# A change to a kernel

A Trainium2 kernel in raw Bass. Each change is traced through the code before it is run; then its result is given, and at the end why.

## The inputs

From the reference program:

~~~python
D_MODEL = 1024
BATCH = 1
SEQ = 256
DEPTH = 2
GRID_W = 64
CTX_LEN = 256
HEAD_DIM = 64
N_Q_HEADS = 12
N_KV_HEADS = 4
Q_PER_KV = N_Q_HEADS // N_KV_HEADS
ATTN_WIDTH = N_Q_HEADS * HEAD_DIM
KV_WIDTH = N_KV_HEADS * HEAD_DIM
N_FOURIER_GROUPS = 4
FOURIER_GROUP_DIM = 64
FOURIER_WIDTH = N_FOURIER_GROUPS * FOURIER_GROUP_DIM
MIX_WIDTH = ATTN_WIDTH + FOURIER_WIDTH
EVEN_IN_WIDTH = ATTN_WIDTH + 2 * KV_WIDTH + FOURIER_WIDTH
EVEN_SPLITS = (ATTN_WIDTH, ATTN_WIDTH + KV_WIDTH, ATTN_WIDTH + 2 * KV_WIDTH)
CONV_WIDTH = D_MODEL
CONV_K = 3
D_FF = 2816
N_EXPERTS = 8
TOP_K = 2
D_EXPERT = 3584
Q_BLOCK = 128
ROPE_THETA = 10000.0
ROPE_AXIS_DIM = HEAD_DIM // 2
NORM_EPS = 1e-6
N_EVEN = (DEPTH + 1) // 2
N_ODD = DEPTH // 2
kernel_name = 'hybrid_fourier_gqa_shortconv_moe_dit'
_drawn_inputs = setup_inputs
def setup_inputs(seed: int = 0) -> dict:
    key = jax.random.key(seed)
    ks = jax.random.split(key, 21)
    D = D_MODEL
    f32 = jnp.float32
    return {
        'x': jax.random.normal(ks[0], (BATCH, SEQ, D), f32),
        'c': jax.random.normal(ks[1], (BATCH, D), f32),
        'ctx': jax.random.normal(ks[2], (BATCH, CTX_LEN, D), f32),
        'c_ctx': jax.random.normal(ks[3], (D,), f32),
        'ada_w': _normal(ks[4], (DEPTH, D, 6 * D), D),
        'ada_b': 0.02 * jax.random.normal(ks[5], (DEPTH, 6 * D), f32),
        'norm_w': 1.0 + 0.05 * jax.random.normal(ks[6], (DEPTH, 4, D), f32),
        'e_w_in': _normal(ks[7], (N_EVEN, D, EVEN_IN_WIDTH), D),
        'e_q_gain': 1.0 + 0.05 * jax.random.normal(ks[8], (N_EVEN, HEAD_DIM), f32),
        'e_k_gain': 1.0 + 0.05 * jax.random.normal(ks[9], (N_EVEN, HEAD_DIM), f32),
        'e_w_out': _normal(ks[10], (N_EVEN, MIX_WIDTH, D), MIX_WIDTH),
        'e_ffn_gate': _normal(ks[11], (N_EVEN, D, D_FF), D),
        'e_ffn_up': _normal(ks[12], (N_EVEN, D, D_FF), D),
        'e_ffn_down': _normal(ks[13], (N_EVEN, D_FF, D), D_FF),
        'o_w_in': _normal(ks[14], (N_ODD, D, 3 * CONV_WIDTH), D),
        'o_conv_w': _normal(ks[15], (N_ODD, CONV_K, CONV_WIDTH), CONV_K),
        'o_w_out': _normal(ks[16], (N_ODD, CONV_WIDTH, D), CONV_WIDTH),
        'o_router': _normal(ks[17], (N_ODD, D, N_EXPERTS), D),
        'o_exp_gate': _normal(ks[18], (N_ODD, N_EXPERTS, D, D_EXPERT), D),
        'o_exp_up': _normal(ks[19], (N_ODD, N_EXPERTS, D, D_EXPERT), D),
        'o_exp_down': _normal(ks[20], (N_ODD, N_EXPERTS, D_EXPERT, D), D_EXPERT),
    }
def setup_inputs(seed=0):
    import zlib
    import numpy as np
    out = dict(_drawn_inputs(seed))
    spreads = {}
    factors = {'e_q_gain': 3.7, 'e_k_gain': 2.891}
    for name, (base, spread) in spreads.items():
        noise = np.random.default_rng([zlib.crc32(name.encode()), seed]).standard_normal(out[name].shape)
        drawn = base * np.exp(spread * noise) if base else spread * noise
        out[name] = jnp.asarray(drawn.astype(out[name].dtype))
    for name, factor in factors.items():
        out[name] = (out[name] * factor).astype(out[name].dtype)
    return out
~~~

## The kernel

This version passes the check below. Parts that the changes do not touch are left out, as marked.

~~~python
from contextlib import ExitStack
import numpy as np
import concourse.bass as bass
from concourse import mybir
P = 128
D = 1024
KD = D // P
SEQ = 256
TB = SEQ // P
CTX = 256
NKB = (SEQ + CTX) // P
HD = 64
# ... lines 13 to 19 left out
E = 8
DE = 3584
NFE = DE // P
EPS = 1e-6
SCALE = HD ** -0.5
RING = 7
UNIT = 4096
BANK = 512
PART = 256
WIDTHS = (64, 96, 128, 144, 160, 192, 256)
WIDE = 2
TURN_AFTER = NFE // 4 - 1
BLOCKS = {64: [(0, 64)], 96: [(0, 64), (64, 32)], 128: [(0, 128)], 144: [(0, 128), (128, 32)],
# ... lines 33 to 53 left out
    order += [("owout", j) for j in range(2)]
    return order
ORDER = stream_order()
AT = {what: n for n, what in enumerate(ORDER)}
BASE = len(ORDER)
GU_UNITS = NFE // 2
PER_EXPERT = GU_UNITS + NFE // 4
# ... lines 61 to 66 stand in the diff
LAYOUTS = [(0, 64), (0, 128), (64, 32), (128, 32), (128, 64), (128, 128)]
def build(nc, stream, x_in, ctx_in, vecs, consts, rope, dft, gains, ada_b, norm_w, late, out):
    ctx = ExitStack()
    with ctx:
        def sb(name, shape, dt=F32):
            return ctx.enter_context(nc.sbuf_tensor(name, shape, dt))
        def sem(name):
            return ctx.enter_context(nc.semaphore(name))
        ring = sb("ring", [P, RING, UNIT])
        x = sb("x", [P, TB, D])
        hT = sb("hT", [P, KD, SEQ])
# ... lines 78 to 95 left out
        ps = ctx.enter_context(nc.psum_tensor("ps", [P, 8, BANK], F32))
# ... lines 97 to 105 left out
        mixT = hT
# ... lines 107 to 121 left out
        gated_e = hT[:, 0:4, :].rearrange("p (r k) t -> p r k t", r=2)
# ... lines 123 to 133 left out
        ramp, before, beats = acc[:, 5632:5889], acc[:, 5889:6017], acc[:, 4720:4848]
        iota, iota1 = ramp[:, 0:SEQ], ramp[:, 1:SEQ + 1]
        duel = acc[:, 2048:2304].rearrange("p (b e h f) -> p b e h f", b=TB, e=E, h=2)
        router_s = acc[:, 4848:4912].rearrange("p (k e) -> p k e", e=E)
        shift_r = acc[:, 4912:4976].rearrange("p (e k) -> p e k", e=E)
        shift_sum, shift_logit = acc[:, 4976:4984], acc[:, 4984:4992]
        junk = hTe[:, :, :].rearrange("p k t -> p (k t)").rearrange("p (b d) -> p b d", b=TB)
        def small(a, n, w):
# ... lines 142 to 149 stand in the diff
        silu_ok, mod_sums, mod_ok = sem("silu_ok"), sem("mod_sums"), sem("mod_ok")
        dchain, achain, pchain = sem("dve_chain"), sem("act_chain"), sem("pool_chain")
        root, xn_ok, xT_ok, x_ok = sem("root"), sem("xn_ok"), sem("xT_ok"), sem("x_ok")
        hT_act, hT_dve, raw_act, raw_dve = sem("hT_act"), sem("hT_dve"), sem("raw_act"), sem("raw_dve")
        proj, square, ssum, qk_root = sem("proj"), sem("square"), sem("ssum"), sem("qk_root")
        head_ok, v_ok = sem("head_ok"), sem("v_ok")
        kT_ps, kT_ok, fA_ps, fA_ok, qT_ps, qT_ok, f_ps, f_ok = (
            sem(n) for n in ("kT_ps", "kT_ok", "fA_ps", "fA_ok", "qT_ps", "qT_ok", "f_ps", "f_ok"))
        score, negmax, prob, probT_ps, probT_ok, pv, o_ok = (
            sem(n) for n in ("score", "negmax", "prob", "probT_ps", "probT_ok", "pv", "o_ok"))
        y_ps, norm_p, mod_rows, mod_part_ok = (
            sem(n) for n in ("y_ps", "norm_p", "mod_rows", "mod_part_ok"))
        red_ps, red_ok, rows_ok, ada_acc = sem("red_ps"), sem("red_ok"), sem("rows_ok"), sem("ada_acc")
        gu_ps, silu_out, a_ok = sem("gu_ps"), sem("silu_out"), sem("a_ok")
        c_out, z_ok, conv_ps = sem("c_out"), sem("z_ok"), sem("conv_ps")
        logit_ps, exp_in, exp_out, chosen_ok, rank_ps, width_ok = (
            sem(n) for n in ("logit_ps", "exp_in", "exp_out", "chosen_ok", "rank_ps", "width_ok"))
        sel_ok, gather_ps, hTe_act, hTe_dve = (
            sem(n) for n in ("sel_ok", "gather_ps", "hTe_act", "hTe_dve"))
        e_ps, e_silu, e_a, eT_ps, eT_ok, selT_ok, ye_ps, ye_act, ye_dve, comb_ps, comb_ok = (
            sem(n) for n in ("e_ps", "e_silu", "e_a", "eT_ps", "eT_ok", "selT_ok", "ye_ps", "ye_act", "ye_dve",
                             "comb_ps", "comb_ok"))
        table_empty, entries_ok, table_s, rows_out_s, lists_in, token_at_ok, rows_back = (
            sem(n) for n in ("table_empty", "entries_ok", "table_s", "rows_out", "lists_in", "token_at_ok", "rows_back"))
        stored = sem("stored")
        router_ok, shift_ps, rows_free, hTe_wide, y_sq = (
            sem(n) for n in ("router_ok", "shift_ps", "rows_free", "hTe_wide", "y_sq"))
        def slot(what):
# ... lines 178 to 184 stand in the diff
            c = 4 * (TB * norm + b)
            return stat[:, c:c + 1], stat[:, c + 1:c + 2], stat[:, c + 2:c + 3]
        def post_stat(norm, b):
            c = 40 + 3 * (TB * norm + b)
            return stat[:, c:c + 1], stat[:, c + 1:c + 2], stat[:, c + 2:c + 3]
        def part_stat(kind, post, b):
            c = 64 + 2 * (6 * kind + TB * post + b)
# ... lines 192 to 197 left out
            c = sum(HEADS[:blk])
            return hstat[:, i, c:c + HEADS[blk]]
        def y_bank(b):
            return ps[:, 4 + 2 * b:6 + 2 * b, :]
        block = ctx.enter_context(nc.Block())
        @block.sync
        def _(sp):
# ... lines 205 to 221 stand in the diff
            wait_landed(pool, ("mod", 2))
            pool.dma_start(rope_t.rearrange("p w c b n -> p (w c b n)"), rope).then_inc(tables_in, 16)
            pool.dma_start(gain_t.rearrange("p w c n -> p (w c n)"), gains.to_broadcast([P, 256])).then_inc(tables_in, 16)
            pool.wait_ge(pchain, 1)
            pool.dma_start(acc[0:1, 0:4096], ada_b[0:1, 2048:6144]).then_inc(bias_in, 16)
            wait_landed(pool, ("mod", 3))
# ... lines 228 to 259 left out
            def load_list(o):
                s0, n = LAYOUTS[o]
                for r in range(P // n):
                    pool.dma_start(slot_list[n * r:n * (r + 1), o * E:(o + 1) * E, :].rearrange("p e w -> p (e w)"),
                                   by_slot[s0:s0 + n, :]).then_inc(lists_in, 16)
# ... lines 265 to 287 left out
        def _(act):
            links = [0]
            def link(ins):
                links[0] += 1
                ins.then_inc(achain, 1)
                act.wait_ge(achain, links[0])
# ... lines 294 to 301 left out
            for b in range(TB):
                rms(x[:, b, :], xn[:, b, :], pre_stat(0, b), D)
            act.wait_ge(xT_ok, TB)
            for j in range(4):
                act.activation(hT[:, 2 * j:2 * j + 2, :].rearrange("p k t -> p (k t)"), ps[:, j, :],
# ... lines 307 to 318 left out
            for b in range(TB):
                rms(ctx_x[:, b, :], acc[:, 4096 + D * b:4096 + D * (b + 1)], pre_stat(1, b), D)
# ... lines 321 to 328 left out
            for blk in range(8):
# ... lines 330 to 338 left out
                elif blk >= 6:
# ... lines 340 to 381 left out
            def squares_x(post, pre, b):
                st, part = pre_stat(pre, b), part_stat(1, post, b)
# ... lines 384 to 389 left out
            def root_x(post, pre, b):
                st, part = pre_stat(pre, b), part_stat(1, post, b)
                act.wait_ge(achain, links[0])
                act.activation(st[1], st[0], ACT.Sqrt, bias=part[1], scale=1.0 / D).then_inc(root, 1)
            def post_pre(post, pre):
                for b in range(TB):
# ... lines 396 to 401 left out
                    for k in range(KD // 2):
                        act.activation(hT[:, k, b * P:(b + 1) * P], ps[:, 4 + 2 * b, k * P:(k + 1) * P],
# ... lines 404 to 415 left out
            for b in range(TB):
# ... lines 417 to 419 left out
                act.activation(hT[:, 0:KD // 2, b * P:(b + 1) * P],
# ... lines 421 to 440 left out
            with act.Fori(0, E) as e:
                act.reg_alu(which, widths, 7, ALU.bitwise_and)
                act.reg_alu(widths, widths, 3, ALU.logical_shift_right)
                def take_turned(u):
                    act.wait_ge(eT_ps, e * GU_UNITS + u + 1)
                    act.activation(aT_e[:, u, :, :].rearrange("p b n -> p (b n)"), ps[:, 6 + u % 2, :],
                                   ACT.Copy).then_inc(eT_ok, 1)
                def silu_units(wide):
                    for u in range(GU_UNITS):
                        act.wait_ge(e_ps, e * GU_UNITS + u + 1)
# ... lines 451 to 454 left out
                    if wide:
                        act.sem_inc(eT_ok, GU_UNITS)
                    else:
                        take_turned(GU_UNITS - 1)
# ... lines 459 to 483 left out
        def _(dve):
            links = [0]
            def link(ins):
                links[0] += 1
                ins.then_inc(dchain, 1)
                dve.wait_ge(dchain, links[0])
# ... lines 490 to 492 left out
            def norm_rows(src, dst, st):
# ... lines 494 to 496 left out
                dve.tensor_scalar(dst, src, st[2], None, ALU.mult).then_inc(xn_ok, 1)
            dve.wait_ge(x_in_s, 16)
            for b in range(TB):
                norm_rows(x[:, b, :], xn[:, b, :], pre_stat(0, b))
            dve.wait_ge(small_in, 32)
            def shift_scale(h):
# ... lines 503 to 505 left out
                link(dve.tensor_tensor(mods0[:, :, ks, :], ps[:, 6, 0:32].rearrange("p (s k v) -> p s k v", s=2, v=2)[:, :, ks, :],
                                       b0.unsqueeze(3).to_broadcast([P, 2, KD // 2, 2]), ALU.add))
                for v in range(2):
                    dve.tensor_copy(ab[:, v, 1, ks], mods0[:, 0, ks, v])
                    last = dve.scalar_tensor_tensor(out=ab[:, v, 0, ks], in0=mods0[:, 1, ks, v], scalar=1.0,
                                                    in1=vec[:, V_G + ks.start:V_G + ks.stop], op0=ALU.add, op1=ALU.mult)
                    if v == 0:
                        link(last)
                        dve.wait_ge(raw_act, 4)
                        for k in range(ks.start, ks.stop):
                            dve.tensor_scalar(hT[:, k, :], hT[:, k, :], ab[:, 0, 0, k:k + 1], ab[:, 0, 1, k:k + 1],
                                              ALU.mult, ALU.add).then_inc(hT_dve, 1)
# ... lines 518 to 520 left out
            for b in range(TB):
                norm_rows(ctx_x[:, b, :], ctx_x[:, b, :], pre_stat(1, b))
# ... lines 523 to 527 left out
            def ada_unit(layer, s, h, parts=range(4), cols=slice(0, D)):
# ... lines 529 to 534 left out
                for k in parts:
                    last = dve.scalar_tensor_tensor(out=dst, in0=slot(what)[:, k * D:(k + 1) * D][:, cols],
                                                    scalar=silu_c[:, 4 * h + k, 0:1], in1=dst,
                                                    op0=ALU.mult, op1=ALU.add)
# ... lines 539 to 544 left out
                dve.wait_ge(used[n % RING], n // RING + 1)
                dve.sem_inc(ada_acc, 1)
            def head_block(blk):
# ... lines 548 to 555 left out
                dve.tensor_reduce(hcols(0, blk), heads, AX, ALU.add).then_inc(ssum, 1)
                dve.wait_ge(qk_root, blk + 1)
                link(dve.reciprocal(hcols(2, blk), hcols(1, blk)))
                link(dve.tensor_tensor(heads, ps[:, blk, 0:nh * HD].rearrange("p (h d) -> p h d", d=HD),
                                       hcols(2, blk).unsqueeze(2).to_broadcast([P, nh, HD]), ALU.mult))
                if 2 <= blk < NKB:
                    dve.tensor_tensor(heads, heads, gain_t[:, 1, 0:1, :].to_broadcast([P, nh, HD]),
                                      ALU.mult).then_inc(head_ok, 1)
                    return
                b = blk % 2
                dve.tensor_tensor(roped[:, 0:nh * HD].rearrange("p (h d) -> p h d", d=HD), heads,
                                  rope_t[:, w, 0, b:b + 1, :].to_broadcast([P, nh, HD]), ALU.mult)
                for a in range(2):
# ... lines 569 to 571 left out
                    last = dve.tensor_tensor(to, part, tab.unsqueeze(1).to_broadcast([P, nh, 2, 16]), ALU.mult)
                link(last)
                dve.tensor_tensor(dst, roped[:, 0:nh * HD], rotated[:, 0:nh * HD], ALU.add).then_inc(head_ok, 1)
                dve.wait_ge(head_ok, blk + 1)
            dve.wait_ge(tables_in, 64)
            for w in range(2):
                for c in range(2):
                    last = dve.tensor_tensor(rope_t[:, w, c, :, :], rope_t[:, w, c, :, :],
                                             gain_t[:, w, c:c + 1, :].to_broadcast([P, TB, HD]), ALU.mult)
# ... lines 581 to 586 left out
            for n in range(TB * NQ + 6):
# ... lines 588 to 597 left out
                if 0 <= m < TB * NQ:
                    dve.wait_ge(prob, m + 1)
                    link(dve.reciprocal(att[:, 2, m:m + 1], att[:, 1, m:m + 1]))
                    dve.tensor_scalar(probs[:, m % 4, :], probs[:, m % 4, :], att[:, 2, m:m + 1], None,
                                      ALU.mult).then_inc(norm_p, 1)
# ... lines 603 to 607 left out
            def gate_half(i, bank):
                half = gg[:, i // 2, (i % 2) * BANK:(i % 2 + 1) * BANK]
                dve.tensor_tensor(half, half, ps[:, bank, :], ALU.mult).then_inc(red_ok, 1)
            def rows_out(bank):
                dve.tensor_copy(red_rows, ps[:, bank, :]).then_inc(rows_ok, 1)
            def factors(pre, bank, g):
                def blocks(a):
                    return a.rearrange("p (r m) -> p r m", m=4)
                src = ps[:, bank, 0:16].rearrange("p (m r) -> p r m", r=4)
                dve.tensor_copy(blocks(ab[:, pre, 1, :]), src[:, 0:2, :])
                dve.scalar_tensor_tensor(out=blocks(ab[:, pre, 0, :]), in0=src[:, 2:4, :], scalar=1.0,
                                         in1=blocks(vec[:, V_G + KD * g:V_G + KD * (g + 1)]), op0=ALU.add,
                                         op1=ALU.mult).then_inc(red_ok, 1)
# ... lines 621 to 632 left out
            def add_y(post, b):
                st = post_stat(post, b)
                for h in range(2):
                    dve.wait_ge(y_sq, 2 * (TB * post + b) + h + 1)
                    cols = slice(h * BANK, (h + 1) * BANK)
                    dve.tensor_tensor(xn[:, b, cols], y_bank(b)[:, h, :], gg[:, post % 2, cols], ALU.mult)
# ... lines 639 to 641 left out
                for h in range(2):
                    cols = slice(h * BANK, (h + 1) * BANK)
                    dve.scalar_tensor_tensor(out=x[:, b, cols], in0=xn[:, b, cols], scalar=st[2], in1=x[:, b, cols],
                                             op0=ALU.mult, op1=ALU.add).then_inc(x_ok, 1)
            def post_pre(post, pre, last_factors=None):
                for b in range(TB):
                    add_y(post, b)
                    norm_rows(x[:, b, :], xn[:, b, :], pre_stat(pre, b))
# ... lines 650 to 652 left out
                    for k in range(KD // 2, KD):
                        dve.tensor_scalar(hT[:, k, b * P:(b + 1) * P], ps[:, 5 + 2 * b, (k % 4) * P:(k % 4 + 1) * P],
                                          ab[:, pre, 0, k:k + 1], ab[:, pre, 1, k:k + 1], ALU.mult,
                                          ALU.add).then_inc(hT_dve, 1)
# ... lines 657 to 660 left out
            for j in range(NF):
                dve.wait_ge(silu_out, j + 1)
                dve.tensor_tensor(aT[:, j * SEQ:(j + 1) * SEQ], gated[:, j % 4, :], ps[:, j % 4, SEQ:2 * SEQ],
                                  ALU.mult).then_inc(a_ok, 1)
# ... lines 665 to 676 left out
            for j in range(KD):
                r = j % 2
                dve.wait_ge(c_out, j + 1)
                link(dve.tensor_tensor(conv_in[:, r, 1:SEQ + 1], conv_c[:, r, :], ps[:, 2 * r + 1, 0:SEQ], ALU.mult))
                link(dve.tensor_scalar(conv_s[:, r, :], conv_in[:, r, 0:SEQ], vec[:, V_CONV + j:V_CONV + j + 1],
                                       None, ALU.mult))
                for t in (1, 2):
                    c = V_CONV + KD * t + j
                    link(dve.scalar_tensor_tensor(out=conv_s[:, r, :], in0=conv_in[:, r, t:t + SEQ],
                                                  scalar=vec[:, c:c + 1], in1=conv_s[:, r, :], op0=ALU.mult,
                                                  op1=ALU.add))
                dve.tensor_tensor(aT[:, j * SEQ:(j + 1) * SEQ], conv_s[:, r, :], ps[:, 2 * r, 0:SEQ],
                                  ALU.mult).then_inc(z_ok, 1)
# ... lines 690 to 703 left out
            dve.tensor_tensor(router_s, router, ab[:, 4, 0, :].unsqueeze(2).to_broadcast([P, KD, E]), ALU.mult)
            link(dve.tensor_tensor(shift_r, router.rearrange("p k e -> p e k"),
                                   ab[:, 4, 1, :].unsqueeze(1).to_broadcast([P, E, KD]), ALU.mult))
            dve.tensor_reduce(shift_sum, shift_r, AX, ALU.add).then_inc(router_ok, 1)
            for b in range(TB):
                add_y(2, b)
                if b == 0:
                    dve.wait_ge(shift_ps, 1)
                    dve.tensor_copy(shift_logit, ps[:, 1, 0:E])
                dve.wait_ge(xT_ok, 4 * TB + b + 1)
# ... lines 714 to 722 stand in the diff
            dve.tensor_tensor(duel[:, :, :, 0, :], others, selves, ALU.is_ge)
            link(dve.tensor_tensor(duel[:, :, :, 1, :], others, selves, ALU.is_gt))
            both = duel.rearrange("p b e h f -> p b (e h f)")
            link(dve.tensor_tensor(both, both, beats.unsqueeze(1).to_broadcast([P, TB, 2 * E * E]), ALU.mult))
            link(dve.tensor_reduce(rank, duel.rearrange("p b e h f -> p b e (h f)"), AX, ALU.add))
            dve.tensor_scalar(chosen, rank, 2.0, None, ALU.is_lt).then_inc(chosen_ok, 1)
            dve.tensor_scalar(first, rank, 0.0, None, ALU.is_equal)
            link(dve.tensor_scalar(second, rank, 1.0, None, ALU.is_equal))
            link(dve.tensor_tensor(rank, second, logit, ALU.mult))
            dve.tensor_reduce(rt[:, 1, :], rank, AX, ALU.add)
            link(dve.tensor_reduce(rt[:, 0, :], logit, AX, ALU.max))
            dve.tensor_tensor(rt[:, 3, :], rt[:, 1, :], rt[:, 0, :], ALU.subtract).then_inc(exp_in, 1)
            dve.wait_ge(rank_ps, 1)
            link(dve.scalar_tensor_tensor(out=slot_of, in0=ps[:, 1, 0:TB * E].rearrange("p (b e) -> p b e", b=TB),
                                          scalar=1.0, in1=chosen, op0=ALU.add, op1=ALU.mult))
# ... lines 738 to 745 left out
            link(dve.tensor_scalar(wsum, count, float(WIDTHS[0]), None, ALU.is_gt))
            for w in WIDTHS[1:-1]:
                link(dve.scalar_tensor_tensor(out=wsum, in0=count, scalar=float(w), in1=wsum, op0=ALU.is_gt, op1=ALU.add))
            link(dve.tensor_tensor(wsum, wsum, pow8, ALU.mult))
            link(dve.tensor_reduce(hstat[0:1, 1, 0:1], wsum, AX, ALU.add))
            dve.tensor_copy(widths_at[:, :], hstat[0:1, 1, 0:1]).then_inc(width_ok, 1)
            def take_gather(count):
                for k in range(KD // 2, KD):
                    if k % 2 == 0:
                        dve.wait_ge(gather_ps, count + k // 2 + 1)
                    dve.tensor_scalar(hTe[:, k, :], ps[:, k // 2, (k % 2) * SEQ:(k % 2 + 1) * SEQ],
                                      ab[:, 4, 0, k:k + 1], ab[:, 4, 1, k:k + 1], ALU.mult,
                                      ALU.add).then_inc(hTe_dve, 1)
            for k in range(KD // 2, KD):
                if k % 2 == 0:
                    dve.wait_ge(gather_ps, k // 2 + 1)
                dve.tensor_scalar(hTe[:, k, 0:P], ps[:, k // 2, (k % 2) * SEQ:(k % 2) * SEQ + P],
                                  ab[:, 4, 0, k:k + 1], ab[:, 4, 1, k:k + 1], ALU.mult, ALU.add).then_inc(hTe_dve, 1)
            dve.wait_ge(exp_out, 1)
            link(dve.tensor_scalar(rt[:, 5, :], rt[:, 4, :], 1.0, None, ALU.add))
            link(dve.reciprocal(rt[:, 6, :], rt[:, 5, :]))
            link(dve.tensor_tensor(rt[:, 7, :], rt[:, 4, :], rt[:, 6, :], ALU.mult))
# ... lines 768 to 770 left out
            link(dve.scalar_tensor_tensor(out=logit, in0=slot_of, scalar=float(E),
                                          in1=expert_ids.unsqueeze(1).to_broadcast([P, TB, E]),
                                          op0=ALU.mult, op1=ALU.add))
            link(dve.tensor_tensor(first, first, logit, ALU.mult))
            link(dve.tensor_tensor(second, second, logit, ALU.mult))
            at = row_of.rearrange("p (b j) -> p b j", j=2)
            link(dve.tensor_reduce(at[:, :, 0], first, AX, ALU.add))
            link(dve.tensor_reduce(at[:, :, 1], second, AX, ALU.add))
# ... lines 779 to 783 left out
            def weigh(e):
                dve.reg_alu(which, widths, 7, ALU.bitwise_and)
                dve.reg_alu(widths, widths, 3, ALU.logical_shift_right)
                dve.reg_alu(wide, which, WIDE, ALU.is_ge)
                dve.reg_alu(list0, wide, E, ALU.mult)
                dve.reg_alu(wide, which, WIDTHS.index(160), ALU.is_ge)
                dve.reg_alu(list1, which, wide, ALU.subtract)
                dve.reg_alu(wide, which, WIDE, ALU.is_lt)
                dve.reg_alu(list1, list1, wide, ALU.add)
                dve.reg_alu(list1, list1, E, ALU.mult)
                dve.reg_alu(list0, list0, e, ALU.add)
                dve.reg_alu(list1, list1, e, ALU.add)
                dve.wait_ge(lists_in, 16 * sum(P // n for _, n in LAYOUTS))
                for b, r in enumerate((list0, list1)):
                    at = bass.ds(dve.snap(r, min_val=0, max_val=len(LAYOUTS) * E - 1), 1)
                    last = dve.tensor_scalar(selT[:, b, :], iota, slot_list[:, at, 0], slot_list[:, at, 1],
                                             ALU.is_equal, ALU.mult)
                last.then_inc(selT_ok, 1)
            with dve.Fori(0, E) as e:
                for u in range(GU_UNITS):
                    dve.wait_ge(e_silu, e * GU_UNITS + u + 1)
# ... lines 805 to 812 stand in the diff
                with dve.If(e < E - 1):
                    take_gather(e * 4 + 4)
                for i in range(4):
                    dve.wait_ge(comb_ps, e * 4 + i + 1)
                    part = y_sum[:, i // 2, (i % 2) * BANK:(i % 2 + 1) * BANK]
                    dve.tensor_tensor(part, part, ps[:, 4 + i, :], ALU.add).then_inc(comb_ok, 1)
            for b in range(TB):
# ... lines 820 to 823 left out
                link(dve.scalar_tensor_tensor(out=xn[:, b, :], in0=y_sum[:, b, :], scalar=st[2],
                                              in1=gg[:, 1, :], op0=ALU.mult, op1=ALU.mult))
                dve.tensor_tensor(x[:, b, :], x[:, b, :], xn[:, b, :], ALU.add).then_inc(x_ok, 1)
        @block.tensor
        def _(pe):
# ... lines 829 to 838 left out
            def mod_products(n):
# ... lines 840 to 842 left out
                for half in range(2):
                    for r in range(4):
                        last = pe.matmul(ps[32 * r:32 * r + 2, 4 + n % 2, :], silu_c[:, 2 * r + half, :],
                                         w[:, 2 * r + half, :], start=(half == 0), stop=(half == 1))
# ... lines 847 to 857 left out
            def project_in(blk, ks):
                unit = ("win", 0 if blk < 4 else 1 if blk < 6 else 2)
                lhs, lhs_ok = (hTc, hT_act) if blk in (2, 3) else (hT, hT_dve)
# ... lines 861 to 915 left out
            def scores(n):
                i, b = n // 4, (n // 2) % 2
                for half in range(2):
                    keys = slice(half * SEQ, (half + 1) * SEQ)
                    for a in range(2):
# ... lines 921 to 923 left out
                        if half:
# ... lines 925 to 1007 left out
            def wait_hT(pre, b, k):
                half = KD // 2
                pe.wait_ge(hT_act if k < half else hT_dve, KD + KD * (pre - 2) + half * b + k % half + 1)
# ... lines 1011 to 1048 left out
            def gu_products(j, t0, t1, before=None):
                w = slot(("gu", j // 2)).rearrange("p (f g k n) -> p f g k n", f=2, g=2, k=KD)
                for g in range(2):
                    for k in range(KD):
                        last = pe.matmul(ps[:, j % 4, g * SEQ + t0:g * SEQ + t1], w[:, j % 2, g, k, :],
                                         hT[:, k, t0:t1], start=(k == 0), stop=(k == KD - 1))
# ... lines 1055 to 1090 left out
            def conv_products(i, t0, t1):
# ... lines 1092 to 1094 left out
                for k in range(KD):
                    last = pe.matmul(ps[:, bank, c + t0:c + t1], w[:, i % 4, k, :], hT[:, k, t0:t1],
# ... lines 1097 to 1111 left out
            for i in range(3 * KD):
# ... lines 1113 to 1120 left out
                elif i == 3:
# ... lines 1122 to 1131 left out
                pe.wait_ge(red_ok, 10)
                columns(0)
            def shift_of_router():
                pe.wait_ge(router_ok, 1)
                pe.matmul(ps[:, 1, 0:E], ones, shift_sum, start=True, stop=True).then_inc(shift_ps, 1)
            project([("owout", 0), ("owout", 1)], 4, KD, lambda k: aT[:, k * SEQ:(k + 1) * SEQ], 4,
                    {(0, KD - 2): gates_conv, (1, 0): columns_conv, (1, KD - 3): shift_of_router}, z_ok)
# ... lines 1139 to 1144 stand in the diff
                    last = pe.matmul(ps[:, 0, b * E:(b + 1) * E], hT[:, k, b * P:(b + 1) * P], router_s[:, k, :],
                                     start=(k == 0), stop=(k == KD - 1))
                    if (b, k) == (0, 0):
                        used_up(last, ("owout", 1))
                last.then_inc(logit_ps, 1)
            pe.wait_ge(chosen_ok, 1)
            pe.wait_ge(late_in, 32)
            pe.matmul(ps[:, 1, 0:E], before, chosen[:, 0, :], start=True, stop=True)
            pe.matmul(ps[:, 1, E:2 * E], before, chosen[:, 1, :], start=True, stop=False)
            pe.matmul(ps[:, 1, E:2 * E], ones, chosen[:, 0, :], start=False, stop=True)
            pe.matmul(ps[0:1, 4, 0:E], ones[:, 0:1], chosen[:, 0, :], start=True, stop=False)
# ... lines 1156 to 1165 left out
                return last
            def turn_expert(e):
                pe.wait_ge(rows_back, e * 32 + 32)
                pe.wait_ge(e_a, e * GU_UNITS + GU_UNITS)
                for j in range(4):
                    for i in range(2):
                        for b in range(TB):
# ... lines 1173 to 1182 stand in the diff
            on_pe, program = {pe.engine}, nc.cur_bb.parent
            widths, which, at = (pe.alloc_register(f"pe_{n}") for n in ("widths", "which", "expert"))
            def next_width():
                pe.reg_alu(which, widths, 7, ALU.bitwise_and)
                pe.reg_alu(widths, widths, 3, ALU.logical_shift_right)
            def enter_arm(name):
                for i, width in enumerate(WIDTHS[:-1]):
                    pe.br_eq(which, i, on_true=f"arm{width}", on_false=f"{name}_not{width}")
                    nc.switch_bb(f"{name}_not{width}")
                pe.addr_align(256, offset=255, max_nops=0)
                pe.br(f"arm{WIDTHS[-1]}")
            def is_wide(width):
                return WIDTHS.index(width) >= WIDE
            def wide_steps(width):
                return [(b, g, k) for b in range(2) for g in range(2) for k in range(KD)] if is_wide(width) else []
            def done_before(width, u):
                if not is_wide(width) and any(n == 32 for _, n in BLOCKS[width]):
                    return [] if u % 2 else [u - 2, u - 1] if u else []
                return [u - 1] if u else []
            def turn(e, width, u):
                pe.wait_ge(e_a, e * GU_UNITS + u + 1)
                if u >= 2:
                    pe.wait_ge(eT_ok, e * GU_UNITS + u - 1)
                for b, (s0, n) in enumerate(BLOCKS[width]):
# ... lines 1207 to 1209 left out
                        last = pe.transpose(ps[:, 6 + u % 2, b * 256 + c * P:b * 256 + (c + 1) * P],
                                            aT_e[:, u, b, c * P:(c + 1) * P], ident)
                last.then_inc(eT_ps, 1)
            def gate_up(e, width):
                for u in range(GU_UNITS):
                    landed_of(e, u)
                    if u >= 2:
# ... lines 1217 to 1234 stand in the diff
                                to = ps[n * r:n * (r + 1), bank, :]
                                if tiles > 1:
                                    w = w.rearrange("p (g c n) -> p g c n", g=2, c=2)[:, :, r % 2, :]
                                    to = to.rearrange("p (g c n) -> p g c n", g=2, c=2)[:, :, 0, :]
# ... lines 1239 to 1244 stand in the diff
                        pe.wait_ge(comb_ok, e * 4 + 4)
                    if u and not is_wide(width):
                        turn(e, width, u - 1)
            def down(e, width):
                done, count = done_before(width, GU_UNITS), 0
                blocks = list(enumerate(BLOCKS[width]))
                final = NFE // 4 - 1
                for d in range(NFE // 4):
                    s = landed_of(e, GU_UNITS + d)
                    pe.wait_ge(e_a if is_wide(width) else eT_ok, e * GU_UNITS + 2 * d + 2)
# ... lines 1255 to 1260 stand in the diff
                            pe.wait_ge(eT_ok, (e + 1) * GU_UNITS)
# ... lines 1262 to 1267 stand in the diff
                                a_T = aT_e[:, u, b, c:c + n]
                                if is_wide(width):
                                    a_T = aT_e[:, j // 2, j % 2, s0:s0 + n]
                                for half in (h,) if tiles == 1 else (0, 1):
                                    r = half * (tiles // 2) + f % (tiles // 2) if tiles > 1 else 0
                                    last = pe.matmul(ps[n * r:n * (r + 1), 4 + bank, :], a_T,
                                                     w[:, f, half * BANK:(half + 1) * BANK],
# ... lines 1275 to 1280 stand in the diff
                        if d < final and b == len(blocks) - 1:
                            last.then_inc(used[s], 1)
                        if d == 0 and b == 0 and not is_wide(width):
                            turn(e, width, GU_UNITS - 1)
                    if d == TURN_AFTER:
                        with pe.If(e < E - 1):
                            turn_expert(e)
                if is_wide(width):
                    pe.sem_inc(eT_ps, GU_UNITS)
            def combine(e, width):
# ... lines 1291 to 1293 left out
                blocks = BLOCKS[width]
                for b, (s0, n) in enumerate(blocks):
                    for i in range(4):
                        t, h = i // 2, i % 2
                        rows, y0 = (slice(0, P), h * BANK) if n == P else (slice(64 * h, 64 * (h + 1)), 0)
                        last = pe.matmul(ps[:, 4 + i, :], selT[rows, b, t * P:(t + 1) * P],
                                         y_slot[rows, b, y0:y0 + BANK], start=(b == 0), stop=(b == len(blocks) - 1))
                        if b == 0 and i == 0:
                            last.then_inc(used[(BASE + PER_EXPERT - 1) % RING], 1)
                        elif b == len(blocks) - 1 and i:
# ... lines 1304 to 1308 left out
            for i, width in enumerate(WIDTHS[:-1]):
                pe.br_eq(which, i, on_true=f"first{width}", on_false=f"first_not{width}")
                nc.switch_bb(f"first_not{width}")
            pe.br(f"first{WIDTHS[-1]}")
            def enter_first(width):
                with nc.body(f"first{width}", parent=program, valid_engines=on_pe):
                    if is_wide(width):
                        pe.wait_ge(sel_ok, 2)
                        pe.wait_ge(hTe_act, 4)
                        pe.wait_ge(hTe_dve, 4)
                        gather(slice(P, SEQ)).then_inc(rows_free, 1)
# ... lines 1320 to 1335 stand in the diff
                    combine(e, width)
                    pe.reg_alu(at, at, 1, ALU.add)
# ... lines 1338 to 1344 stand in the diff
    import concourse.bacc as bacc
    from concourse.bass_utils import run_bass_kernel_spmd
    a = {k: np.ascontiguousarray(v) for k, v in inputs.items()}
    f32 = np.float32
    stream = np.empty((UNITS, P, UNIT), f32)
    ada_w = a["ada_w"].reshape(2, KD, P, 6, D)
# ... lines 1351 to 1359 left out
    o_in = a["o_w_in"][0].reshape(KD, P, 3, KD, P).transpose(1, 3, 2, 0, 4).reshape(P, 6, UNIT)
    for n, (kind, *j) in enumerate(ORDER):
        if kind == "mod":
            half = ada_w[0, :, :, j[0] // 2, (j[0] % 2) * BANK:(j[0] % 2 + 1) * BANK]
            stream[n] = half.transpose(1, 0, 2).reshape(P, UNIT)
        elif kind == "win":
            stream[n] = w_in[:, BANK * j[0]:BANK * (j[0] + 1)].reshape(KD, P, BANK).transpose(1, 0, 2).reshape(P, UNIT)
        elif kind in ("ada0", "ada1"):
            layer = int(kind[3])
            s = j[0] + 2 * (layer == 0)
            stream[n] = ada_w[layer, 4 * j[1]:4 * j[1] + 4, :, s, :].transpose(1, 0, 2).reshape(P, UNIT)
        elif kind == "wout":
            stream[n] = rows(w_out, j[0])
        elif kind == "gu":
            stream[n] = gate_up(a["e_ffn_gate"][0], a["e_ffn_up"][0], j[0]).transpose(2, 3, 0, 1, 4).reshape(P, UNIT)
        elif kind == "down":
            r = rows(a["e_ffn_down"][0], j[0])
            stream[n, :, :r.shape[1]] = r
            stream[n, :, r.shape[1]:] = 0
        elif kind == "owin":
            stream[n] = o_in[:, j[0]]
        else:
            stream[n] = rows(a["o_w_out"][0], j[0])
    for e in range(E):
        for j in range(GU_UNITS):
            gu = gate_up(a["o_exp_gate"][0, e], a["o_exp_up"][0, e], j)
            stream[BASE + e * PER_EXPERT + j] = gu.transpose(2, 1, 0, 3, 4).reshape(P, UNIT)
        for j in range(NFE // 4):
            stream[BASE + e * PER_EXPERT + GU_UNITS + j] = rows(a["o_exp_down"][0, e], j)
# ... lines 1389 to 1419 left out
    arrays = {
        "stream": stream, "x_in": a["x"][0], "ctx_in": a["ctx"][0], "vecs": vecs, "consts": consts,
# ... lines 1422 to 1431 left out
~~~

## The check

Each version is built for the chip and then run in the instruction-level simulator with its race detector on. The run must end, and the outputs must be finite and agree with the reference within bounds. A version can fail by a data race, a semaphore race, a deadlock, NaN or inf, wrong values, a read of memory that it has not written, or a refusal by the build. The simulator fills memory that was never written with NaN and refuses most reads of bytes that still belong to an earlier tile. The race detector takes semaphore waits and drains, with what follows from them, as order. Queue order serves between TensorE's matmuls and transposes, except in the row-tile case below; on another engine it does not order a compute instruction's write after an earlier compute instruction's read, whatever the distance. It also counts as data races, when nothing orders them, two engines on one PSUM bank and 32-partition quadrant, reads included; two matmuls from different row tiles of one tiling mode into one bank and quadrant; and two Pool instructions in which different Q7 cores both read or both write the same 16 partitions, the cores being counted from each operand's start partition. A wait on an engine's compute instruction covers its earlier compute instructions. Most reads of SBUF or PSUM bytes last written under another tensor's name are refused, padding included.

## Change 1, to the kernel above

~~~diff
--- before.py
+++ after.py
@@ -61,6 +61,9 @@
 UNITS = BASE + E * PER_EXPERT
 assert PER_EXPERT % RING == 0 and len(WIDTHS) <= 8
 LAPS = PER_EXPERT // RING
+HALF = UNIT // 2
+def base_units(s):
+    return (BASE - s + RING - 1) // RING
 V_C, V_B0, V_G, V_CONV, V_ROUTER, V_END = 0, 16, 32, 64, 88, 152
 C_ID, C_ONE, C_REV, C_PICK, C_ROWS, C_POW, C_EXP, C_TOK, C_END = 0, 128, 256, 264, 266, 270, 278, 286, 288
 EMPTY = 65536.0
@@ -142,8 +145,9 @@
             return acc[:, 6024 + a:6024 + a + 2 * n].rearrange("p (b e) -> p b e", b=TB)[:, :, 0:w]
         logit, rank, first, second, chosen = (small(16 * i, 8, 8) for i in range(5))
         slot_of = small(80, 8, 8)
-        landed = [sem(f"landed{s}") for s in range(RING)]
+        landed = [[sem(f"landed{s}_{h}") for h in range(2)] for s in range(RING)]
         used = [sem(f"used{s}") for s in range(RING)]
+        first_used = [sem(f"first_used{s}") for s in range(RING)]
         small_in, x_in_s, ctx_in_s, tables_in = sem("small_in"), sem("x_in"), sem("ctx_in"), sem("tables_in")
         rows_in, bias_in, late_in = sem("rows_in"), sem("bias_in"), sem("late_in")
         acc_zero, tables_ok, psum_zero, eps_ok = sem("acc_zero"), sem("tables_ok"), sem("psum_zero"), sem("eps_ok")
@@ -178,7 +182,8 @@
             return ring[:, AT[what] % RING, :]
         def wait_landed(eng, what):
             n = AT[what]
-            eng.wait_ge(landed[n % RING], 16 * (n // RING + 1))
+            for h in range(2):
+                eng.wait_ge(landed[n % RING][h], 16 * (n // RING + 1))
         def used_up(ins, what):
             ins.then_inc(used[AT[what] % RING], 1)
         def pre_stat(norm, b):
@@ -205,17 +210,40 @@
             sp.dma_start(vec[:, :], vecs).then_inc(small_in, 16)
             sp.dma_start(cst[:, :], consts).then_inc(small_in, 16)
             sp.dma_start(x[:, :, :], x_in.rearrange("(b p) d -> p b d", p=P)).then_inc(x_in_s, 16)
+            def load(n, s, h):
+                sp.dma_start(ring[:, s, h * HALF:(h + 1) * HALF],
+                             stream[n, :, h * HALF:(h + 1) * HALF]).then_inc(landed[s][h], 16)
             for s in range(RING):
                 if s == AT["mod", 1]:
                     sp.dma_start(ctx_x, ctx_in.rearrange("(b p) d -> p b d", p=P)).then_inc(ctx_in_s, 16)
-                sp.dma_start(ring[:, s, :], stream[s, :, :]).then_inc(landed[s], 16)
-            with sp.Fori(1, UNITS // RING) as lap:
+                for h in range(2):
+                    load(s, s, h)
+            with sp.Fori(1, BASE // RING + 1) as lap:
                 for s in range(RING):
                     sp.wait_ge(used[s], lap)
-                    sp.dma_start(ring[:, s, :], stream[lap * RING + s, :, :]).then_inc(landed[s], 16)
+                    for h in range(2):
+                        load(lap * RING + s, s, h)
+            lap = BASE // RING + 1
+            for s in range(RING):
+                if (lap - 1) * RING + s < BASE:
+                    sp.wait_ge(used[s], lap)
+                else:
+                    sp.wait_ge(first_used[s], 1)
+                load(lap * RING + s, s, 0)
+                sp.wait_ge(used[s], lap)
+                load(lap * RING + s, s, 1)
+            with sp.Fori(BASE // RING + 2, UNITS // RING) as lap:
+                for s in range(RING):
+                    sp.wait_ge(first_used[s], lap - base_units(s))
+                    load(lap * RING + s, s, 0)
+                    sp.wait_ge(used[s], lap)
+                    load(lap * RING + s, s, 1)
+            lap = UNITS // RING
             for s in range(UNITS % RING):
-                sp.wait_ge(used[s], UNITS // RING)
-                sp.dma_start(ring[:, s, :], stream[UNITS - UNITS % RING + s, :, :]).then_inc(landed[s], 16)
+                sp.wait_ge(first_used[s], lap - base_units(s))
+                load(lap * RING + s, s, 0)
+                sp.wait_ge(used[s], lap)
+                load(lap * RING + s, s, 1)
         @block.gpsimd
         def _(pool):
             pool.memset(acc[:, 0:4096], 0.0).then_inc(pchain, 1)
@@ -714,9 +742,11 @@
                 dve.tensor_copy(hT[:, KD // 2:KD, b * P:(b + 1) * P],
                                 ps[:, 5 + 2 * b, :].rearrange("p (k t) -> p k t", k=KD // 2)).then_inc(hT_dve, KD // 2)
                 norm_rows(x[:, b, :], xn[:, b, :], pre_stat(4, b))
+            for b in range(TB):
                 dve.wait_ge(logit_ps, b + 1)
-                link(dve.scalar_tensor_tensor(out=logit[:, b, :], in0=ps[:, 0, b * E:(b + 1) * E],
-                                              scalar=pre_stat(4, b)[2], in1=shift_logit, op0=ALU.mult, op1=ALU.add))
+                last = dve.scalar_tensor_tensor(out=logit[:, b, :], in0=ps[:, 0, b * E:(b + 1) * E],
+                                                scalar=pre_stat(4, b)[2], in1=shift_logit, op0=ALU.mult, op1=ALU.add)
+            link(last)
             dve.wait_ge(late_in, 32)
             others = logit.unsqueeze(2).to_broadcast([P, TB, E, E])
             selves = logit.unsqueeze(3).to_broadcast([P, TB, E, E])
@@ -805,8 +835,7 @@
                     q = 2 * (u % 2)
                     dve.tensor_tensor(aT_e[:, u, :, :], gated_e[:, u % 2, :, :], ps[:, q:q + 2, SEQ:2 * SEQ],
                                       ALU.mult).then_inc(e_a, 1)
-                    if u == 7:
-                        weigh(e)
+                weigh(e)
                 for b in (1, 0):
                     dve.wait_ge(ye_ps, e * 4 + 3 - 2 * b)
                     dve.tensor_copy(y_slot[:, b, BANK:2 * BANK], ps[:, 5 + 2 * b, :]).then_inc(ye_dve, 1)
@@ -1139,6 +1168,7 @@
             pe.wait_ge(red_ok, 11)
             for b in range(TB):
                 if b == 1:
+                    pe.addr_align(256, offset=0, max_nops=0)
                     turn(4, 1)
                 for k in range(KD):
                     wait_hT(4, b, k)
@@ -1173,10 +1203,12 @@
                             last = pe.transpose(ps[:, j, i * SEQ + b * P:i * SEQ + (b + 1) * P],
                                                 xn[:, b, (2 * j + i) * P:(2 * j + i + 1) * P], ident)
                     last.then_inc(gather_ps, 1)
-            def landed_of(e, i):
+            def landed_of(e, i, h=0):
                 n = BASE + i
-                pe.wait_ge(landed[n % RING], e * (16 * LAPS) + 16 * (n // RING + 1))
+                pe.wait_ge(landed[n % RING][h], e * (16 * LAPS) + 16 * (n // RING + 1))
                 return n % RING
+            def half_done(ins, i):
+                ins.then_inc(first_used[(BASE + i) % RING], 1)
             pe.wait_ge(xn_ok, 5 * TB)
             pe.wait_ge(sel_ok, 1)
             gather(slice(0, P))
@@ -1217,18 +1249,29 @@
                         pe.wait_ge(e_a, e * GU_UNITS + u - 1)
                     done, count = done_before(width, u), 0
                     for b, g, k in wide_steps(width):
+                        if (b, g, k) == (0, 0, KD // 2):
+                            landed_of(e, u, 1)
+                        if u == 0 and (b, g) == (0, 0) and k >= KD // 2:
+                            pe.wait_ge(hTe_dve, e * 4 + k - KD // 2 + 1)
                         w = ring[:, (BASE + u) % RING, k * 512 + g * 256 + b * P:k * 512 + g * 256 + (b + 1) * P]
                         last = pe.matmul(ps[:, 2 * (u % 2) + b, g * SEQ:g * SEQ + width], w, hTe[:, k, 0:width],
                                          start=(k == 0), stop=(k == KD - 1))
                         if count < len(done):
                             last.then_inc(used[(BASE + done[count]) % RING], 1)
+                        elif (b, g, k) == (1, 1, KD // 2):
+                            half_done(last, u)
                         count += 1
                     for b, (s0, n) in enumerate([] if is_wide(width) else BLOCKS[width]):
                         tiles = P // n
                         if tiles == 4 and u % 2 == 0:
                             continue
                         bank = 2 * (u % 2) + b
+                        finished = ([] if b < len(BLOCKS[width]) - 1 else [u - 1, u] if tiles == 4 else [u])
                         for k in range(KD):
+                            if b == 0 and k == KD // 2:
+                                landed_of(e, u, 1)
+                            if u == 0 and k >= KD // 2:
+                                pe.wait_ge(hTe_dve, e * 4 + k - KD // 2 + 1)
                             for r in range(tiles):
                                 v = u if tiles < 4 else u - 1 + r // 2
                                 w = ring[:, (BASE + v) % RING, k * 512:(k + 1) * 512]
@@ -1239,6 +1282,8 @@
                                 last = pe.matmul(to, hTe[:, k, s0:s0 + n], w, start=(k == 0), stop=(k == KD - 1))
                                 if count < len(done):
                                     last.then_inc(used[(BASE + done[count]) % RING], 1)
+                                elif k == KD // 2 and r < len(finished):
+                                    half_done(last, finished[r])
                                 count += 1
                     last.then_inc(e_ps, 1)
                     if u == 1:
@@ -1255,6 +1300,9 @@
                     w = ring[:, s, :].rearrange("p (f n) -> p f n", f=4)
                     if d == final and len(blocks) * 2 - (blocks[-1][1][1] < P) < 4:
                         pe.sem_inc(ye_ps, 4 - len(blocks) * 2 + (blocks[-1][1][1] < P))
+                    passes = [(b, h) for b, (s0, n) in (blocks[::-1] if d == final else blocks)
+                              for h in (((1, 0) if d == final else (0, 1)) if n == P else (0,))]
+                    first_pass, last_pass = passes[0], passes[-1]
                     for b, (s0, n) in (blocks[::-1] if d == final else blocks):
                         tiles = P // n
                         if d == 0 and b == 1 and not is_wide(width):
@@ -1262,6 +1310,8 @@
                         for h in ((1, 0) if d == final else (0, 1)) if tiles == 1 else (0,):
                             bank = 2 * b + h
                             for f in range(4):
+                                if f == 2 and (b, h) == first_pass:
+                                    landed_of(e, GU_UNITS + d, 1)
                                 j = 4 * d + f
                                 u = j // 2 if tiles < 4 else 2 * d + 1
                                 c = n * (f % 2 if tiles < 4 else f)
@@ -1275,6 +1325,8 @@
                                                      start=(j < max(1, tiles // 2)), stop=(j >= NFE - max(1, tiles // 2)))
                                     if count < len(done):
                                         last.then_inc(used[(BASE + done[count]) % RING], 1)
+                                    elif f == 2 and (b, h) == last_pass and half == h:
+                                        half_done(last, GU_UNITS + d)
                                     count += 1
                             if d == final:
                                 last.then_inc(ye_ps, 2 if (b, width) == (1, 96) else 1)
@@ -1320,16 +1372,16 @@
                         pe.wait_ge(hTe_wide, KD)
                     else:
                         pe.sem_inc(rows_free, 1)
-                    if width == WIDTHS[-1]:
-                        pe.addr_align(256, offset=255, max_nops=0)
                     pe.br(f"arm{width}")
-            for width in (64, 96, 256):
+            for width in (96, 64):
                 enter_first(width)
+            with nc.body("first_pad", parent=program, valid_engines=on_pe):
+                pe.addr_align(256, offset=0, max_nops=0)
+                pe.br(f"arm{WIDTHS[0]}")
             for width in WIDTHS:
                 with nc.body(f"arm{width}", parent=program, valid_engines=on_pe):
                     e = pe.snap(at, min_val=0, max_val=E - 1)
                     pe.wait_ge(hTe_act, e * 4 + 4)
-                    pe.wait_ge(hTe_dve, e * 4 + 4)
                     gate_up(e, width)
                     next_width()
                     down(e, width)
@@ -1338,7 +1390,7 @@
                     pe.br_lt(at, E, on_true=f"after{width}", on_false="experts_done")
                     nc.switch_bb(f"after{width}")
                     enter_arm(f"after{width}")
-            for width in WIDTHS[2:-1]:
+            for width in WIDTHS[2:]:
                 enter_first(width)
             nc.switch_bb("experts_done", parent=program)
 def kernel(**inputs):
~~~

### Trace

1. Hunks in order.
 - Constants: `HALF` = 2048 and `base_units(s)`.
 - Semaphores: `landed` becomes 7×2, and `first_used` adds 7.
 - `wait_landed`: waits on both halves.
 - SP: every stream load is split in two; new transitional lap, expert laps and tail.
 - DVE router: the logit operation leaves the first `for b` loop for a second one, with a single `link` (PSUM bank 0, `logit_ps`, `logit`).
 - DVE experts: `weigh(e)` moves from u == 7 to after the u loop (`selT`).
 - PE router: an `addr_align` before `turn(4, 1)`.
 - PE: `landed_of` takes h; `half_done` is new.
 - `gate_up`: second-half waits, per-k `hTe_dve` waits, `half_done`.
 - `down`: `passes`, a second-half wait at f == 2, `half_done`.
 - Arms: first-entry bodies reordered, `first_pad` added, the `hTe_dve` wait on arm entry removed.

2. Semaphore supply. The change adds 14 names. The visible declarations total about 122, below the 256 on the core, of which some are reserved. That likely fits.

3. SP lap arithmetic. PER_EXPERT = 14 + 7 = 21, LAPS = 3.
 - `base_units(s)` counts the n < BASE with n % 7 == s.
 - The base loop runs laps 1 to BASE // 7. Its last trip replaces unit (BASE//7 − 1)·7 + s ≤ BASE − 1, a base unit, so waiting only on `used[s] >= lap` is right.
 - In the transitional lap, slots with `(lap - 1) * RING + s < BASE` replace base units; the others replace the first expert unit of that slot, so `first_used[s] >= 1` fits.
 - At lap BASE//7 + 2, a slot s < BASE % 7 has base_units = BASE//7 + 1 and waits for 1; other slots wait for 2. Both equal the expert units of that slot preceding the new one.
 - The tail uses lap = UNITS // 7 with the same formula. The counts agree.

4. Can two loads be in flight on one `landed[s][h]`? The next load of a half follows `first_used` or `used`, which PE, or DVE for the ada units, raises after waiting for that half. For base units `wait_landed` waits on both halves. Each increment therefore belongs to one lap, and the check finds no mixing.

5. Does `half_done` fire too early in `gate_up`? The expert stream is stored with k outermost (`k * 512 + ...`), so bytes of k 0 to 3 fill columns 0 to 2047.
 - Wide: the signal sits on (1, 1, 4), count 28, after every k < 4 of all four passes. `done` holds at most one entry, so the `elif` is reached.
 - Width 64: one block, `finished = [u]`, signalled at k = 4, r = 0, count 8.
 - Width 96: block (0, 64) signals nothing; block (64, 32) runs for odd u, with `finished = [u - 1, u]` on r = 0 and 1 at k = 4. All four column tiles at k < 4 were issued earlier.
 The Trainium skill says MATMULs start and complete in program order, so the completion covers the earlier reads. Closed.

6. `down`. The slot is viewed with f = 4, so f 0 and 1 are the first half. The wait falls at f == 2 of `first_pass`, and the signal at f == 2 of `last_pass` with half == h. For width 64, d = 0, that matmul has count 4 against a `done` of one entry; for width 96 the last pass comes later. For d = 6 `passes` reverses blocks and h in the same way as the loop. One signal per unit results.

7. Could SP's in-order wait on `used[s]` starve PE? While SP waits for unit m to be finished, units m + 1 to m + 6 are fully requested. The release of an expert unit m comes within unit m itself, unit m + 1 or m + 2, or in `combine`, none of which needs unit m + 7. No cycle appears.

8. The removed `pe.wait_ge(hTe_dve, e * 4 + 4)`. In `gate_up`, u = 0 waits for e·4 + 1 at k = 4 up to e·4 + 4 at k = 7; DVE signals `hTe[:, k, :]` in that order. DVE reads gather banks 2 and 3 (k // 2), while u = 0 writes banks 0 and 1. Unit u = 1 writes banks 2 and 3 only after the k = 7 wait. For the wide first entry the wait for 4 in `enter_first` stays. This holds.

9. `weigh(e)` later. It writes `selT` after the u loop, further from the previous `combine`, whose `comb_ps` DVE awaited at the end of trip e − 1. PE's gate and `down` steps do not need `selT`; the head of `combine` is left out. The move brings no visible cycle.

10. The router loops on DVE. Before the change each b ran `add_y`, the hT copy, `norm_rows`, then `dve.wait_ge(logit_ps, b + 1)` and the read of `ps[:, 0, b * E:(b + 1) * E]`. Thus the b = 0 read preceded the b = 1 hT copy.
 Now the DVE order is: copy for b = 0, `norm_rows` 0, copy for b = 1 (`.then_inc(hT_dve, KD // 2)`), `norm_rows` 1, wait logit_ps ≥ 1, read `ps[:, 0, 0:8]`, wait logit_ps ≥ 2, read `ps[:, 0, 8:16]`.
 PE for b = 1 runs `turn(4, 1)`, then for each k `wait_hT(4, b, k)` and a matmul into `ps[:, 0, 8:16]`; `last.then_inc(logit_ps, 1)` follows inside the b loop.

11. Is the DVE read of `ps[:, 0, 0:8]` ordered against those eight b = 1 matmuls?
 - PE after the read: its waits are `hT_act` for k 0 to 3 and `hT_dve` for k 4 to 7. The final `hT_dve` increment is now on the b = 1 copy, which comes before the read. Nothing makes PE wait for the read; the next DVE signal after it is the link on `dchain`, awaited by DVE alone, then `chosen_ok`, which PE awaits after both groups.
 - Read after PE: the wait value is 1, which the b = 0 group satisfies. The second wait, for 2, comes after the read is issued.
 - Through `norm_rows(…, pre_stat(4, 1))`: its inner lines are left out, but its visible role takes the statistic and raises `xn_ok`; the printed `root` comes from ACT's Sqrt on sums of x, not from the logit products.
 So neither direction is ordered.

12. Are the two accesses on the same bank and quadrants? Both are in bank 0 over all 128 partitions; only columns differ. The Trainium skill says that disjoint columns of one bank and quadrant still collide when two engines access it, and the check counts this as a data race. In time the two also lie close: the b = 1 copy releases the k ≥ 4 matmuls while DVE does one `norm_rows` and then the read.

13. Remaining places. `addr_align` and `first_pad` touch only instruction addresses; every width keeps a first body, 96 and 64 before the arms and 128 to 256 after. `link(last)` covers both logit writes through a wait on the later one. No new operand is illegal for its engine.

14. Weighing. The split ring, its counts and the moved `hTe_dve` waits hold up. The split router loop leaves the DVE read of bank 0 for b = 0 unordered with PE's b = 1 products into the same bank. That absence of order does not depend on the schedule, so the race detector should report it before any expert work. The forecast is a data race, a PSUM bank conflict.

Verdict before the run: it fails with a data race (chance of passing: 8 in 100).

### Result

The version failed with a data race.

~~~text
PsumBankConflict: PSUM bank conflict (core 0): DVE READ(ps) and the earlier PE WRITE(ps) both use PSUM bank 0, partitions 0-31, and nothing orders them: the earlier instruction is PE instruction #1317 and engine DVE is only synchronized with PE instructions through #1309.
Prior Instruction I-3771 :  PE Matmult wait:S[hT_dve]>=32 out=[dt.float32@ps_set+8:[[4096, 128], [1, 8]]] in=[dt.float32@acc_set+4904:[[6144, 128], [1, 8]], dt.float32@hT_set+1920:[[2048, 128], [1, 128]]] start_tensor_calc=False stop_tensor_calc=True tile_size=(128, 128) tile_position=(0, 0)  update:S[logit_ps]++1
Current Instruction I-1897 : DVE TensorScalarPtr wait:S[logit_ps]>=1 out=[dt.float32@acc_set+6024:[[6144, 128], [1, 8]]] in=[dt.float32@ps_set:[[4096, 128], [1, 8]], dt.float32@stat_set+34:[[128, 128], [1, 1]], dt.float32@acc_set+4984:[[6144, 128], [1, 8]]] op0=AluOpType.mult reverse0=False op1=AluOpType.add reverse1=False apply_transpose=False is_tensor_scalar_addr=False is_scalar_tensor_tensor=True is_tensor_tensor_scan=False negate_second_output=False 
~~~

## Trying a fix

Step 11 found this: DVE I-1897, waiting only for logit_ps>=1, reads ps bank 0 unordered with PE I-3771 (#1317, b = 1; DVE is synchronized through #1309). DVE must await both logit groups before either read; per-block waiting before the b = 1 copy would undo the split.

~~~diff
--- before.py
+++ after.py
@@ -743,6 +743,6 @@
                                 ps[:, 5 + 2 * b, :].rearrange("p (k t) -> p k t", k=KD // 2)).then_inc(hT_dve, KD // 2)
                 norm_rows(x[:, b, :], xn[:, b, :], pre_stat(4, b))
+            dve.wait_ge(logit_ps, TB)
             for b in range(TB):
-                dve.wait_ge(logit_ps, b + 1)
                 last = dve.scalar_tensor_tensor(out=logit[:, b, :], in0=ps[:, 0, b * E:(b + 1) * E],
                                                 scalar=pre_stat(4, b)[2], in1=shift_logit, op0=ALU.mult, op1=ALU.add)
~~~

The wait for TB = 2 covers every router matmul, and PE's next visible work awaits `chosen_ok`, raised after both reads. No cycle appears: the b = 1 group needs `hT_dve` from the copy, which DVE issues before the new wait. The remaining risk is a fault hidden behind this one, in the half-slot ring, the moved `hTe_dve` waits or the later `weigh(e)`, whose counts nonetheless agree when recounted in the printed lines. Chance of passing: 85 in 100.

The patched version passed the check.

The run confirms that `dve.wait_ge(logit_ps, TB)` closes the reported pair; it proves no other hunk alone, and the patched version was not run on a chip. This is a cure: both router groups end before either read. The b = 0 read now waits for the b = 1 products too; their overlap in one bank was the fault itself. The split loop and single `link(last)` stay. "DVE must await both logit groups" is too strong, since separating the banks would also serve.

## Why change 1 failed

The rule, from the check and the Trainium skill's PSUM page, goes by bank and quadrant, not by columns. Before the change the b = 0 read and its `link` preceded DVE's b = 1 `add_y` and copy. The copy held back k = 4 to 7; k = 0 to 3 likely waited through `turn(4, 1)`, whose body is left out. In the change the copy comes before the read, and PE waits for no later DVE signal before it writes the b = 1 products. On a chip an overlap raises `PSUM_COLLISION` and the read can return wrong data, by that page; not run.

The trace in hindsight. The forecast was right, by the right cause. Steps 10 to 12 decided it, and they hold.

Step 2's "about 122" recounts to exactly 122 visible declarations. The counts 28 in step 5, 4 in step 6 and `base_units` in step 3 recount as stated.

The patched version keeps the split loads, `half_done`, the moved `hTe_dve` waits, the late `weigh(e)` and the arm order, so the closings of steps 3 to 9 and 13 met no objection in the simulator, though no run tested any of them alone. Steps 9 and 11 leaned on left-out lines, the head of `combine` and the inside of `norm_rows`.

To carry over. When a PSUM read is moved later on its engine, list the signals of that engine that now come before it, and check whether they release another engine's access to the same bank and quadrant, even at other columns, with nothing left to order it against the read.
